# A change to a kernel

A Trainium2 kernel in raw Bass. Each change is traced through the code before it is run; then its result is given, and at the end why.

## The inputs

From the reference program:

~~~python
D_MODEL = 1024
BATCH = 1
SEQ = 256
DEPTH = 1
NORM_EPS = 1e-6
GDN_HEADS = 4
GDN_HEAD_DIM = 128
GDN_WIDTH = GDN_HEADS * GDN_HEAD_DIM
GDN_CONV = 4
GDN_CHUNK = 64
NSA_HEADS = 8
NSA_KV_GROUPS = 2
NSA_GROUP_HEADS = NSA_HEADS // NSA_KV_GROUPS
NSA_HEAD_DIM = 64
NSA_WIDTH = NSA_HEADS * NSA_HEAD_DIM
NSA_KV_WIDTH = NSA_KV_GROUPS * NSA_HEAD_DIM
CMP_BLOCK = 32
CMP_STRIDE = 16
CMP_HIDDEN = 128
SEL_BLOCK = 64
SEL_COUNT = 16
WINDOW = 512
Q_BLOCK = 128
ROPE_THETA = 500000.0
ROPE_DIM = NSA_HEAD_DIM // 4
FORCED_SCORE = 1000.0
NEG_INF = -1e30
FFN_HIDDEN = -(-8 * D_MODEL // (3 * 256)) * 256
IN_SIZES = (3 * GDN_WIDTH, GDN_WIDTH, GDN_HEADS, GDN_HEADS,
            NSA_WIDTH, NSA_KV_WIDTH, NSA_KV_WIDTH, NSA_KV_WIDTH, NSA_KV_WIDTH, NSA_KV_WIDTH, NSA_KV_WIDTH,
            3 * NSA_HEADS, D_MODEL, D_MODEL)
IN_WIDTH = 4 * GDN_WIDTH + 2 * GDN_HEADS + NSA_WIDTH + 6 * NSA_KV_WIDTH + 3 * NSA_HEADS + 2 * D_MODEL
D_MIX = D_MODEL
HEAD_DIM = 64
TOP_K = 2
def setup_inputs(seed=0):
    out = dict(first_inputs(seed))
    for name, value in second_inputs(seed + 1).items():
        if name != "x":
            out[name + "_2"] = value
    return out
def setup_inputs(seed=0):
    import zlib
    import numpy as np
    out = dict(_drawn_inputs(seed))
    spreads = {}
    factors = {'cmp_pos_k': 8.0,
     'cmp_pos_v': 5.399,
     'f_b_in_2': 2.828,
     'f_freq_2': 3.152,
     'norm2_g_2': 3.166,
     'b_group_2': 5.32,
     'b_router_2': 6.145,
     'final_g_2': 2.954}
    for name, (base, spread) in spreads.items():
        noise = np.random.default_rng([zlib.crc32(name.encode()), seed]).standard_normal(out[name].shape)
        drawn = base * np.exp(spread * noise) if base else spread * noise
        out[name] = jnp.asarray(drawn.astype(out[name].dtype))
    for name, factor in factors.items():
        out[name] = (out[name] * factor).astype(out[name].dtype)
    return out
~~~

## The kernel

This version passes the check below. Parts that the changes do not touch are left out, as marked.

~~~python
from contextlib import ExitStack
import concourse.bass as bass
from concourse import mybir
F32 = mybir.dt.float32
I32 = mybir.dt.int32
ALU = mybir.AluOpType
ACT = mybir.ActivationFunctionType
AX_X = mybir.AxisListType.X
P = 128
T = 256
NB = T // P
D = 1024
KT = D // P
H_GDN, DH_GDN = 4, 128
CHUNK = 64
# ... lines 16 to 19 left out
NSA_H, NSA_G, NSA_D = 8, 2, 64
NSA_R = NSA_H // NSA_G
ROPE_HALF = NSA_D // 8
N_HEADS64 = NSA_H + 6 * NSA_G
CMP_BLOCK, CMP_STRIDE = 32, 16
N_CMP = (T - CMP_BLOCK) // CMP_STRIDE + 1
# ... lines 26 to 40 left out
BANK = 512
# ... lines 42 to 46 left out
IDENT, ONES, RANK, CUM, STRICT, LEVEL0 = range(6)
N_LEVEL = 6
DFT_C, DFT_S, CAUSAL, SAME = range(LEVEL0 + N_LEVEL, LEVEL0 + N_LEVEL + 4)
N_SQ = SAME + 1
# ... lines 51 to 61 left out
C_SUM = C_BLK + NSA_H
C_EPS = C_SUM + 2 * NSA_G * N_CMP
C_FIN = C_EPS + 1
C_PICK = C_FIN + KT
N_COLS = C_PICK + N_GRP + N_EXP
R_ALOG, R_DT, R_ONORM = 0, 4, 8
R_FIN1 = R_ONORM + DH_GDN
R_FIN2 = R_FIN1 + D
R_BIAS = R_FIN2 + D
R_IOTA = R_BIAS + N_GRP + N_EXP
# ... lines 72 to 81 stand in the diff
    "ffn_tensor": [("qkv_projected", 2), ("block_made", 35), ("projected", 10), ("plain_made", 2), ("product_made", 7 * (N_FC - 1)), ("down_made", N_FC - 1), ("last_product", 7)],
    "ffn_vector": [("h_sums_ready", 1), ("gated_ready", N_FC), ("low_banks_read", 1)],
    "sums_vector": [("in_sums_ready", 15), ("gu_sums_ready", 3 * (N_FC - 1)), ("dn_sums_ready", N_FC)],
    "copies_scalar": [("main_copied", 15), ("main_out", 3 * (N_FC - 1))],
    "adds_vector": [("blocks_summed", 20), ("gate_summed", 2 * (N_FC - 1))],
    "gate_scalar": [("plain_gate_ready", 1), ("gate_ready", 2 * (N_FC - 1))],
# ... lines 88 to 104 left out
def since(stage, n):
    return PLACE.get(stage, (stage, 0))[1] + n
# ... lines 107 to 114 left out
def spread(ap, axis, n):
    ap = ap.unsqueeze(axis)
    shape = list(ap.shape)
    shape[axis] = n
    return ap.broadcast_to(shape)
def two_layer_program(nc, dram, dump=None):
    with ExitStack() as ctx:
        sig = Signals(nc, ctx)
        def sb(name, *shape, dt=F32):
            return ctx.enter_context(nc.sbuf_tensor("sb_" + name, [P, *shape], dt))[:]
        ps = ctx.enter_context(nc.psum_tensor("ps", [P, 8, BANK], F32))[:]
        ring = sb("ring", SLOTS, 4096)
        squares = sb("squares", N_SQ, P)
        cols = sb("cols", N_COLS)
# ... lines 129 to 132 left out
        own = sb("own", 6, 1024)
        raw = sb("raw", CT, T + TAPS - 1)
        silu_z = sb("silu_z", NB, 512)
        nsa = sb("nsa", NB, N_HEADS64, NSA_D)
# ... lines 137 to 139 left out
        small = sb("small", 512)
        ring_units = ring[:, 4:6, :].rearrange("p s (u n) -> p (s u) n", n=1024)
        unit = [ring_units[:, u, :] for u in range(8)] + [own[:, u, :] for u in range(6)]
        raw_flat = raw.rearrange("p c t -> p (c t)")
        per_head = lambda u: u.rearrange("p (b h n) -> p b h n", b=NB, h=H_GDN)
        convT = ring_units[:, 0:3, :].rearrange("p u (c t) -> p (u c) t", t=T)
        qkT_sq = raw.rearrange("p c t -> p (c t)")[:, 0:2048].rearrange("p (c t) -> p c t", t=T)
        qT = ring_units[:, 0, :].rearrange("p (h b t) -> p b h t", h=H_GDN, b=NB)
# ... lines 148 to 154 stand in the diff
        aT, inv, invT, mid = (per_block(unit[u][:, 0:512]) for u in (9, 10, 11, 13))
        off_of = lambda n: per_block(unit[12][:, 512 * (n % 2):512 * (n % 2) + 512])
        DIAGONAL = (slice(0, CHUNK), slice(CHUNK, P))
        by_half = lambda n: ps[:, 2 + n, :].rearrange("p (b h t) -> p b h t", b=NB, h=H_GDN)
        diag = lambda bank, b: ps[:, bank + b, 0:H_GDN * CHUNK].rearrange("p (h n) -> p h n", h=H_GDN)
        kbg, kd, vb = (per_head(raw_flat[:, u * 1024:(u + 1) * 1024]) for u in range(3))
        uu, wT, vnew = per_head(unit[12]), per_head(unit[13]), per_head(unit[9])
        state = unit[2].rearrange("p (s h n) -> p s h n", s=2, h=H_GDN)
        o_gdn, o_sq = per_head(unit[10]), per_head(unit[11])
        oaT = own[:, 2, :].rearrange("p (h t) -> p h t", t=T)
        piece = lambda n, w: small[:, n:n + w].rearrange("p (b h) -> p b h", b=NB)
        sp_y, sp_m, g_tok, gc, gl = (piece(8 * n, 8) for n in range(5))
        e_last, beta_g, o_ss = (piece(8 * n, 8) for n in range(5, 8))
        pair = lambda bank: ps[:, bank:bank + 2, :].rearrange("p b (h n) -> p b h n", h=H_GDN)
        sq = lambda n: squares[:, n, :]
        ident = sq(IDENT)
        rope = misc[:, 64:704].rearrange("p (i b h d) -> p i b h d", i=2, b=NB, h=N_HEADS64)
# ... lines 172 to 217 left out
        flat_of = lambda t: t.rearrange("p a n -> p (a n)")
# ... lines 219 to 223 left out
        x_spread, x_wide = merge[:, 1, 0, 0:T].rearrange("p (b n) -> p b n", b=NB), merge[:, 0, 0, 0:T]
# ... lines 225 to 261 left out
        filt_norm = small[:, 72:76]
# ... lines 263 to 271 left out
        z_odd = nsa_flat[:, 0:2 * DH2].rearrange("p (c n) -> p c n", n=DH2)
        zF = merge_flat[:, 2048:4096].rearrange("p (s c n) -> p s c n", s=2, c=2)
        prodF = nsa_flat[:, 1024:2048].rearrange("p (s c n) -> p s c n", s=2, c=2)
        cross = gatedT_flat.rearrange("p (s c n) -> p s c n", s=2, c=2)
        specF = hT.rearrange("p k t -> p (k t)").rearrange("p (s c n) -> p s c n", s=2, c=2)
# ... lines 277 to 283 stand in the diff
        wide_scale = small[:, 128:128 + T]
        hyena_bank = lambda n: 4 + (n + 2) % 4
        y_hy = own[:, 1, :].rearrange("p (c t) -> p c t", t=T)
        y_fo = silu_z.rearrange("p b n -> p (b n)").rearrange("p (c t) -> p c t", t=T)
        y_sq_hy, y_sq_fo = m_unit[2], nsa_flat[:, 1024:2048]
# ... lines 289 to 294 left out
        eq_both = small[:, 320:448].rearrange("p (k b e) -> p k b e", k=2, b=NB)
# ... lines 296 to 300 left out
        more, counts, base = vec(564, N_EXP), vec(596, N_EXP), vec(628, N_EXP)
# ... lines 302 to 304 left out
        first, second = vec(1440, NB).rearrange("p (b e) -> p b e", e=1), vec(1442, NB).rearrange("p (b e) -> p b e", e=1)
# ... lines 306 to 342 left out
        def item_steps(pe):
# ... lines 344 to 351 left out
            def turn(bank, part):
# ... lines 353 to 389 left out
        def item_picks(dve, link, par, between=None):
# ... lines 391 to 417 left out
            def link(ins):
                count[0] += 1
                ins.then_inc(sig(name), 1)
                eng.wait_ge(sig(name), count[0])
# ... lines 422 to 434 left out
        def _(sp):
            sp.dma_start(x[:, 0, :], dram["x"][:, 0, :]).then_inc(sig("x0_loaded"), 16)
            sp.dma_start(squares[:, IDENT, :], dram["squares"][:, IDENT, :]).then_inc(sig("ident_loaded"), 16)
            sp.dma_start(cols, dram["cols"]).then_inc(sig("cols_loaded"), 16)
# ... lines 439 to 557 left out
            def load_spare_down(n):
                sp.dma_start(SPARE_DOWN[n], down[:, n * BANK:(n + 1) * BANK]).then_inc(sig("spare_down_loaded"), 16)
# ... lines 560 to 573 left out
            sp.dma_start(hT_flat, down[:, 0:4 * BANK]).then_inc(sig("spare_down_loaded"), 16)
# ... lines 575 to 627 left out
        def _(pool):
# ... lines 629 to 631 left out
            for t in (inv, invT):
                for r in DIAGONAL:
                    pool.tensor_copy(t[r].rearrange("p b h n -> p (b h) n"), spread(ident[r, r], 1, NB * H_GDN)).then_inc(sig("inverse_started"), 1)
# ... lines 635 to 638 left out
        def _(pe):
# ... lines 640 to 648 left out
            def project_block(c, b):
                w = arrived(pe, ("w_in", c)).rearrange("p (k n) -> p k n", n=BANK)
                width = 288 if c == 6 else BANK
                n = 2 * (c - 6) + b
                if n >= 4:
                    pe.wait_ge(sig("projected_out"), n - 3)
                for k in range(KT):
                    m = pe.matmul(ps[:, (n + 2) % 4, 0:width], hT[:, k, b * P:(b + 1) * P], w[:, k, 0:width],
                                  start=(k == 0), stop=(k == KT - 1))
                m.then_inc(sig("projected"), 1)
            def project(c):
                for b in range(NB):
                    project_block(c, b)
# ... lines 662 to 670 left out
            pe.wait_ge(sig("warm_ready"), since("warm_ready", 1))
# ... lines 672 to 682 left out
            for part, tiles in enumerate((range(0, 2), range(2, 4), range(4, KT))):
                if part < 2:
                    pe.wait_ge(sig(f"w_in0_{part}_loaded"), 16)
                else:
                    pe.wait_ge(sig("x_spread"), since("x_spread", 1))
                    for b in range(NB):
                        m = pe.matmul(ps[:, 6, b * P:(b + 1) * P], x_spread[:, b, :], ident, start=True, stop=True)
                    m.then_inc(sig("x_widened"), 1)
# ... lines 691 to 705 left out
            def project_blocks(c):
                summed, copied = 4 * (c - 1), 3 * (c - 1)
                arrived(pe, ("w_in", c))
                if c < 3:
                    a, b = (lambda row, k: in_block(c, k, row)), h_block
                    left, right = in_sums[c], h_right
                else:
                    a, b = (lambda row, k: h_block(k, row)), (lambda k, col: in_block(c, k, col))
                    left, right = h_left, in_sums[c]
                if c == 1:
                    pe.wait_ge(sig("h_scaled"), since("h_scaled", 1))
# ... lines 717 to 724 left out
                block_product(c, 0, left[:, 1], right[:, 1], False)
                block_product(c, 2, left[:, 0], right[:, 0], True)
                pe.wait_ge(sig("in_sums_ready"), since("in_sums_ready", copied + 2))
                pe.wait_ge(sig("main_copied"), since("main_copied", copied + 2))
                block_product(c, 0, left[:, 2], right[:, 2], False)
                pe.wait_ge(sig("in_sums_ready"), since("in_sums_ready", copied + 3))
                pe.wait_ge(sig("blocks_summed"), since("blocks_summed", summed + 1))
                block_product(c, 1, a(1, 1), right[:, 3], True)
                block_product(c, 3, left[:, 3], b(1, 1), True)
            for c in IN_BLOCKS:
                project_blocks(c)
            pe.wait_ge(sig("main_copied"), since("main_copied", 3 * len(IN_BLOCKS)))
            project_block(6, 0)
            pe.wait_ge(sig("blocks_summed"), since("blocks_summed", 4 * len(IN_BLOCKS)))
            project_block(6, 1)
# ... lines 740 to 768 stand in the diff
                pe.wait_ge(sig(done), since(done, 1))
                for b in range(NB):
                    for h in range(H_GDN):
                        m = pe.transpose(pair(4 + 2 * n)[:, b, h, :], src[:, b, h, :], ident)
                m.then_inc(sig("kv_turned"), 1)
            project_block(9, 1)
            pe.wait_ge(sig("kd_ready"), since("kd_ready", 1))
            def attention_step(t):
                if t == 0:
                    pe.wait_ge(sig("roped"), since("roped", 1))
                    for s in range(2):
                        for g in range(NSA_G):
                            for b in range(NB):
                                for l2 in range(2):
                                    at = (2 * s + g) * P + b * CHUNK
                                    m = pe.matmul(ps[l2 * NSA_D:(l2 + 1) * NSA_D, 7, at:at + CHUNK], nsa[:, b, 8 + 2 * s + g, :],
# ... lines 785 to 803 left out
                elif t == 3:
                    pe.wait_ge(sig("nsa_const_loaded"), 48)
# ... lines 806 to 850 left out
            def job_turn(q):
# ... lines 852 to 855 left out
                else:
                    pe.wait_ge(sig("projected_out"), 9)
# ... lines 858 to 870 left out
            pe.wait_ge(sig("projected_out"), 8)
# ... lines 872 to 933 left out
            pe.wait_ge(sig("o_copied"), since("o_copied", 1))
# ... lines 935 to 1010 left out
            def gate_up_plain():
# ... lines 1012 to 1014 left out
                for c in range(4):
# ... lines 1016 to 1018 left out
                    if c == 0:
                        pe.wait_ge(sig("x2_spread"), since("x2_spread", 1))
                        for b in range(NB):
                            wide = pe.matmul(ps[:, 2, b * P:(b + 1) * P], spread_scale[:, b, :], ident, start=True, stop=True)
# ... lines 1023 to 1233 left out
            pe.matmul(ps[:, 3, 32:64], sq(ONES), chosen[:, 0, :], start=False, stop=True).then_inc(sig("ranks_made"), 1)
# ... lines 1235 to 1276 left out
            def last_item(par, n):
# ... lines 1278 to 1291 left out
                for i in range(2):
                    pe.wait_ge(sig(f"last_down{i}_loaded"), 16)
                    item_down(ITEM_SLOTS[par][2], 1 - i, slice(i, i + 1)).then_inc(sig("last_down_made"), 1)
# ... lines 1295 to 1334 left out
        def _(act):
            link = chain(act, "act_chain")
            def root(values, ready, n, done):
                act.wait_ge(sig(ready), since(ready, n))
                act.activation(values, values, ACT.Sqrt).then_inc(sig(done), 1)
            for b in range(NB):
                act.wait_ge(sig(f"x{b}_loaded"), 16)
                act.activation(merge[:, b, 1, :], x[:, b, :], ACT.Square, accum_out=stat[:, b:b + 1]).then_inc(sig("x_squared"), 1)
            act.wait_ge(sig("x_squared"), since("x_squared", NB))
            act.wait_ge(sig("cols_loaded"), 16)
            act.activation(stat[:, 0:NB], stat[:, 0:NB], ACT.Sqrt, bias=cols[:, C_EPS:C_EPS + 1], scale=1.0 / D).then_inc(sig("x_root"), 1)
            act.wait_ge(sig("x_widened"), since("x_widened", 1))
            act.activation(x_wide, ps[:, 6, 0:T], ACT.Copy).then_inc(sig("x_wide_ready"), 1)
            for c in IN_BLOCKS:
                for j, after in enumerate((1, 3, 5)):
# ... lines 1350 to 1352 left out
                    act.activation(in_part[j], in_bank(c, 0), ACT.Copy).then_inc(sig("main_copied"), 1)
                if c == 3:
                    act.wait_ge(sig("blocks_summed"), since("blocks_summed", 12))
                    act.activation(flat_of(silu_z), flat_of(silu_z), ACT.Silu)
# ... lines 1357 to 1359 left out
            act.wait_ge(sig("conv_ready"), since("conv_ready", 1))
            link(act.activation(convT.rearrange("p c t -> p (c t)"), convT.rearrange("p c t -> p (c t)"), ACT.Silu))
            act.activation(qkT_sq.rearrange("p c t -> p (c t)"), convT[:, 0:8, :].rearrange("p c t -> p (c t)"),
                           ACT.Square).then_inc(sig("qk_squared"), 1)
            flat = nsa.rearrange("p b h d -> p b (h d)")
            for b in range(NB):
                act.wait_ge(sig("projected"), since("projected", 1 + b))
# ... lines 1367 to 1385 stand in the diff
            act.activation(e_last, e_last, ACT.Exp)
            act.activation(beta_g, gc, ACT.Exp).then_inc(sig("decays_ready"), 1)
            merge_gates(8, 14)
            def attention_step(t):
                if t == 0:
                    for b in range(NB):
                        act.wait_ge(sig("nq_turned"), since("nq_turned", b + 1))
                        act.activation(nqT[:, :, b * P:(b + 1) * P], ps[:, 4 + b, :].rearrange("p (r t) -> p r t", t=P), ACT.Copy)\
                           .then_inc(sig("nq_ready"), 1)
                    act.wait_ge(sig("nk_turned"), since("nk_turned", 1))
                    act.activation(nkT.rearrange("p s t -> p (s t)"), ps[:, 6, :], ACT.Copy).then_inc(sig("nk_ready"), 1)
                elif t == 1:
                    act.wait_ge(sig("hid_made"), since("hid_made", 1))
                    act.activation(hid_part, ps[:, 4, 0:P], ACT.Copy).then_inc(sig("hid_ready"), 1)
# ... lines 1400 to 1404 left out
                elif t == 5:
                    act.wait_ge(sig("s_cmp_ready"), 1)
                    act.activation(p_cmp, p_cmp, ACT.Exp, scale=float(NSA_D) ** -0.5).then_inc(sig("exp_cmp_ready"), 1)
                elif t == 6:
                    act.wait_ge(sig("p_cmp_turned"), 1)
                    act.activation(p_cmpT.rearrange("p b t -> p (b t)"), ps[:, 7, 0:256], ACT.Copy).then_inc(sig("p_cmpT_ready"), 1)
# ... lines 1411 to 1428 left out
            for n in range(N_LEVEL):
                for b in range(NB if n else 0):
                    act.wait_ge(sig("mid_made"), NB * (n - 1) + b + 1)
                    act.activation(mid[:, b], diag(0, b), ACT.Copy).then_inc(sig("mid_ready"), 1)
                if n == 4:
                    act.wait_ge(sig("projected"), since("projected", 9))
                    act.activation(merge[:, 0, 1, BANK:], ps[:, 6, :], ACT.Copy).then_inc(sig("projected_out"), 1)
                attention_step(2 * n)
                attention_step(2 * n + 1)
            for b in range(NB):
                act.wait_ge(sig("uw_made"), b + 1)
                act.wait_ge(sig("inverse_ready"), NB * (N_LEVEL - 1) + b + 1)
                act.activation(uu[:, b], pair(0)[:, b], ACT.Copy).then_inc(sig("uw_ready"), 1)
            act.wait_ge(sig("uw_made"), NB + 1)
            for n, r in enumerate(DIAGONAL):
                act.activation(wT[:, :, :, r], by_half(n), ACT.Copy).then_inc(sig("uw_ready"), 1)
# ... lines 1445 to 1447 left out
            act.activation(o_gdn, pair(2), ACT.Copy).then_inc(sig("o_copied"), 1)
            act.wait_ge(sig("o_copied"), since("o_copied", 1))
            act.activation(o_sq, o_gdn, ACT.Square).then_inc(sig("o_squared"), 1)
# ... lines 1451 to 1455 left out
            act.activation(oaT.rearrange("p h (b t) -> p b h t", b=NB), pair(0), ACT.Copy).then_inc(sig("oa_ready"), 1)
            for t in range(OUTPUTS_TURNED, FILL_STEPS):
                attention_step(t)
            act.wait_ge(sig("projected_out"), 9)
            act.activation(merge[:, 0, 1, BANK:], merge[:, 0, 1, BANK:], ACT.Sigmoid).then_inc(sig("projected_out"), 1)
            act.wait_ge(sig("projected"), since("projected", 10))
            act.activation(merge[:, 1, 1, BANK:], ps[:, 3, :], ACT.Sigmoid).then_inc(sig("projected_out"), 1)
# ... lines 1463 to 1466 left out
            def merged_out(b):
                for half in range(2):
                    n = 2 * b + half
                    act.wait_ge(sig("merge_turned"), since("merge_turned", n + 1))
                    act.activation(hT[:, 4 * half:4 * half + 4, b * P:(b + 1) * P],
                                   ps[:, n, :].rearrange("p (k t) -> p k t", t=P), ACT.Copy).then_inc(sig("mergedT_ready"), 1)
# ... lines 1473 to 1475 left out
            def x2_square(b):
                act.wait_ge(sig("x2_summed"), since("x2_summed", 2 * b + 2))
                act.activation(merge[:, 1, 1, :], x[:, b, :], ACT.Square, accum_out=stat[:, b:b + 1]).then_inc(sig("x2_squared"), 1)
                act.wait_ge(sig("x2_squared"), since("x2_squared", b + 1))
# ... lines 1480 to 1488 left out
            act.activation(stat[:, 0:NB], stat[:, 0:NB], ACT.Sqrt, bias=cols[:, C_EPS:C_EPS + 1], scale=1.0 / D).then_inc(sig("row_root"), 1)
            act.wait_ge(sig("x2_widened"), since("x2_widened", 1))
            act.activation(wide_scale, ps[:, 2, 0:T], ACT.Copy).then_inc(sig("x2_wide_ready"), 1)
            act.wait_ge(sig("plain_scaled"), 1)
            act.activation(gated[0].rearrange("p i t -> p (i t)"), gated[0].rearrange("p i t -> p (i t)"), ACT.Silu).then_inc(sig("plain_gate_ready"), 1)
            for n in range(1, N_FC):
                made, summed = 7 * (n - 1), 2 * (n - 1)
                for j, after in enumerate((1, 3, 5)):
                    act.wait_ge(sig("product_made"), since("product_made", made + after))
                    act.activation(gu_part_of(n, j), made_half(n, 0), ACT.Copy).then_inc(sig("main_out"), 1)
# ... lines 1499 to 1503 left out
            for src, ready, total in ((x[:, 0, :], 1, 0), (x[:, 1, :], 2, 1), (merge[:, 0, 0, :], 3, 4), (merge[:, 1, 0, :], 4, 5)):
# ... lines 1505 to 1508 left out
                if ready == 2:
                    act.wait_ge(sig("kernF_made"), since("kernF_made", 1))
                    act.activation(kern_odd, ps[:, 2:4, :], ACT.Copy).then_inc(sig("kern_odd_ready"), 1)
# ... lines 1512 to 1514 left out
            for b in range(NB):
                act.activation(x[:, b, :], merge[:, b, 0, :], ACT.Copy, scale=stat[:, b:b + 1]).then_inc(sig("x3_ready"), 1)
            act.wait_ge(sig("scale_spread"), since("scale_spread", 1))
            for b in range(NB):
                act.wait_ge(sig("four_projected"), since("four_projected", b + 1))
                act.activation(u_four[:, b, :], ps[:, 4 + b, :], ACT.Copy, scale=stat[:, 8 + b:9 + b]).then_inc(sig("four_ready"), 1)
            act.wait_ge(sig("scale_wide"), since("scale_wide", 1))
            act.activation(wide_scale, ps[:, 3, 0:T], ACT.Copy).then_inc(sig("scale_ready"), 1)
            for ct in range(NHT):
                act.wait_ge(sig("four1_made"), since("four1_made", ct + 1))
                act.activation(four1[:, ct, :], ps[:, ct, 0:T], ACT.Copy).then_inc(sig("four1_ready"), 1)
            act.wait_ge(sig("four2_made"), since("four2_made", 1))
            cosines = ps[:, 0:2, :].rearrange("p b (c t) -> p (b c) t", t=T)[:, :, 0:N_COS]
            act.activation(four_even, cosines, ACT.Copy).then_inc(sig("four_even_ready"), 1)
            act.activation(y_fo[:, :, 0:N_COS:T // 2], cosines[:, :, 0:N_COS:T // 2], ACT.Copy).then_inc(sig("four_even_ready"), 1)
# ... lines 1530 to 1533 left out
            act.activation(root_fo, root_fo, ACT.Sqrt).then_inc(sig("fo_root"), 1)
            for b in range(NB):
                act.wait_ge(sig("z_turned"), since("z_turned", b + 1))
                act.activation(z_tok[:, b, :], ps[:, 4 + b, :], ACT.Copy).then_inc(sig("z_tok_ready"), 1)
# ... lines 1538 to 1540 left out
            for f in range(2):
                act.wait_ge(sig("zF_made"), since("zF_made", f + 1))
                act.activation(z_odd[:, f, :], ps[:, 4 + f, :], ACT.Copy).then_inc(sig("z_odd_ready"), 1)
# ... lines 1544 to 1548 left out
            act.activation(root_hy, root_hy, ACT.Sqrt).then_inc(sig("hy_root"), 1)
# ... lines 1550 to 1562 left out
            act.activation(stat[:, 0:NB], stat[:, 0:NB], ACT.Sqrt, bias=cols[:, C_EPS:C_EPS + 1], scale=1.0 / D).then_inc(sig("row_root"), 1)
            for b in range(NB):
                act.wait_ge(sig("logitsT_made"), since("logitsT_made", b + 1))
                act.activation(logitsT[:, b, :], ps[:, 5 - b, 0:P], ACT.Copy).then_inc(sig("logitsT_ready"), 1)
            act.wait_ge(sig("ex_ready"), since("ex_ready", 1))
            act.activation(ex, ex, ACT.Exp).then_inc(sig("ex_out"), 1)
            for b in range(NB):
                act.activation(xn[:, b, :], x[:, b, :], ACT.Copy, scale=stat[:, b:b + 1]).then_inc(sig("xn_ready"), 1)
            def silu_gate():
                return act.activation(silu_g.rearrange("p (c h s) -> p c h s", c=2, h=2), by_tile(ps[:, 3, 0:256])[:, :, 0:2, :], ACT.Silu)
            def rows_part_out(n):
                act.wait_ge(sig("gathered"), n + 1)
                act.activation(rows_part, ps[:, 0, 0:256], ACT.Copy).then_inc(sig("rows_part_ready"), 1)
            def silu_table():
                act.activation(stat[:, 15:16], cols[:, C_EPS:C_EPS + 1], ACT.Silu)
            def item_out(n, last=False):
                act.wait_ge(sig("item_gu_made"), n + 1)
                act.activation(gu_part, ps[:, 2, 0:256], ACT.Copy).then_inc(sig("gu_part_ready"), 1)
# ... lines 1581 to 1584 left out
                if not last:
                    act.wait_ge(sig("item_down_made"), n + 1)
                    act.activation(down_part, ps[:, 1, Q_COLS:2 * Q_COLS], ACT.Copy).then_inc(sig("down_out"), 1)
# ... lines 1588 to 1610 left out
            act.activation(stat[:, 0:NB], stat[:, 0:NB], ACT.Sqrt, bias=cols[:, C_EPS:C_EPS + 1], scale=1.0 / D).then_inc(sig("row_root"), 1)
            act.wait_ge(sig("last_scale_ready"), 1)
            act.wait_ge(sig("last_gained"), 2)
            for half in range(2):
                part = x[:, 0, half * BANK:(half + 1) * BANK]
                act.activation(part, part, ACT.Copy, scale=stat[:, 0:1]).then_inc(sig("out_scalar"), 1)
        @block.vector
        def _(dve):
# ... lines 1619 to 1628 left out
            def h_out(n):
                b, half = n // 2, n % 2
                dve.wait_ge(sig("x_turned"), since("x_turned", n + 1))
                dve.tensor_tensor(h_raw[:, 4 * half:4 * half + 4, b * P:(b + 1) * P], ps[:, n, :].rearrange("p (k t) -> p k t", t=P),
                                  spread(cols[:, C_MIX + 4 * half:C_MIX + 4 * half + 4], 2, P), ALU.mult).then_inc(sig("h_ready"), 1)
            dve.memset(zeros, 0.0).then_inc(sig("warm_ready"), 1)
# ... lines 1635 to 1637 left out
            dve.wait_ge(sig("x_root"), since("x_root", 1))
            link(dve.reciprocal(stat[:, 0:NB], stat[:, 0:NB]))
            dve.tensor_copy(x_spread, spread(stat[:, 0:NB], 2, P)).then_inc(sig("x_spread"), 1)
# ... lines 1641 to 1679 left out
            dve.wait_ge(sig("x_wide_ready"), since("x_wide_ready", 1))
# ... lines 1681 to 1684 left out
            ins.then_inc(sig("h_scaled"), 1)
            dve.wait_ge(sig("h_scaled"), since("h_scaled", 1))
# ... lines 1687 to 1695 left out
            def conv_step(group, k):
                for ct in range(4 * group, 4 * group + 4):
                    tap = cols[:, C_CONV + k * CT + ct:C_CONV + k * CT + ct + 1]
                    src = raw[:, ct, k:k + T]
                    if k == 0:
                        ins = dve.tensor_scalar(convT[:, ct, :], src, tap, None, ALU.mult)
                    else:
                        ins = dve.scalar_tensor_tensor(convT[:, ct, :], src, tap, convT[:, ct, :], ALU.mult, ALU.add)
                if (group, k) == (2, TAPS - 1):
# ... lines 1705 to 1710 stand in the diff
                    for j in (0, 2):
                        ins = left_sums(h_left, lambda row, k: h_block(k, row), j)
                    link(ins)
                    link(left_sums(h_left, lambda row, k: h_block(k, row), 1))
                    link(left_sums(h_left, lambda row, k: h_block(k, row), 3))
                made, copied = 7 * (c - 1), 3 * (c - 1)
                one, two, three = (as_home(c, part) for part in in_part)
                bank = lambda j: as_home(c, in_bank(c, j))
# ... lines 1719 to 1732 left out
                dve.tensor_tensor(in_home(c, 0, 0), one, bank(1), ALU.add).then_inc(sig("blocks_summed"), 1)
# ... lines 1734 to 1737 left out
                link(dve.tensor_tensor(two, two, bank(2), ALU.add))
# ... lines 1739 to 1741 left out
                dve.tensor_tensor(in_home(c, 1, 1), three, bank(2), ALU.add).then_inc(sig("blocks_summed"), 1)
                dve.wait_ge(sig("block_made"), since("block_made", made + 6))
                dve.tensor_tensor(in_home(c, 1, 0), three, bank(1), ALU.add).then_inc(sig("blocks_summed"), 1)
                dve.wait_ge(sig("block_made"), since("block_made", made + 7))
                dve.tensor_tensor(in_home(c, 0, 1), two, bank(3), ALU.add).then_inc(sig("blocks_summed"), 1)
                conv_meanwhile(3)
            dve.wait_ge(sig("blocks_summed"), since("blocks_summed", 4 * len(IN_BLOCKS)))
            dve.wait_ge(sig("projected_out"), 2)
            dve.wait_ge(sig("rows_loaded"), 16)
# ... lines 1751 to 1770 stand in the diff
                for h in range(H_GDN):
# ... lines 1772 to 1790 stand in the diff
            link(dve.tensor_tensor(flat(decayT), flat(decayT), spread(sq(CUM), 1, NB * H_GDN), ALU.mult))
            link(dve.tensor_tensor(flat(decay_strict), flat(decayT), spread(sq(STRICT), 1, NB * H_GDN), ALU.mult))
            dve.wait_ge(sig("kk_ready"), since("kk_ready", 1))
            for r in DIAGONAL:
                ins = dve.tensor_tensor(aT[r], pair(4)[r, :, :, r], decay_strict[r, :, :, r], ALU.mult)
            ins.then_inc(sig("a_ready"), 1)
# ... lines 1797 to 1803 stand in the diff
                dve.tensor_tensor(kbg[:, b], pair(4)[:, b], spread(beta_g[:, b], 2, P), ALU.mult)
                dve.tensor_tensor(kd[:, b], pair(4)[:, b], spread(e_last[:, b], 2, P), ALU.mult)
            dve.wait_ge(sig("kv_turned"), since("kv_turned", 2))
            for b in range(NB):
                ins = dve.tensor_tensor(vb[:, b], pair(6)[:, b], spread(beta[:, b], 2, P), ALU.mult)
            ins.then_inc(sig("kd_ready"), 1)
            dve.wait_ge(sig("inverse_started"), 4)
            z_gained = silu_z.rearrange("p b (h n) -> p (b h) n", h=H_GDN)
            dve.tensor_tensor(z_gained, z_gained, spread(rows[:, R_ONORM:R_ONORM + P], 1, NB * H_GDN), ALU.mult)
            gates = lambda b, kind: ctl[:, b, 0:24].rearrange("p (h k) -> p h k", k=3)[:, :, kind]
            mx, total = (soft[:, n:n + 16].rearrange("p (b h) -> p b h", b=NB) for n in (64, 80))
            def attention_step(t):
                if t == 0:
# ... lines 1817 to 1826 left out
                    dve.memset(unit[7][:, 0:64], 0.0).then_inc(sig("hid_zeroed"), 1)
# ... lines 1828 to 1837 left out
                elif t == 4:
# ... lines 1839 to 1845 left out
                    dve.tensor_tensor(p_cmp, p_cmp, spread(mx, 3, CMP_STRIDE), ALU.subtract).then_inc(sig("s_cmp_ready"), 1)
# ... lines 1847 to 1866 left out
            def job_maxima(q):
# ... lines 1868 to 1879 left out
                dve.tensor_scalar(mine, mine, -float(NSA_D) ** -0.5, None, ALU.mult).then_inc(sig("maxima_ready"), 1)
# ... lines 1881 to 1898 left out
            def level_off(n, b):
                dve.tensor_tensor(off_of(n)[:, b], aT[:, b], spread(sq(LEVEL0 + n)[:, 0:CHUNK], 1, H_GDN), ALU.mult).then_inc(sig("off_ready"), 1)
            for n in range(N_LEVEL):
# ... lines 1902 to 1905 left out
                for b in range(NB):
# ... lines 1907 to 1913 left out
                    dve.tensor_tensor(invT[:, b], invT[:, b], diag(0, b) if n else off_of(0)[:, b], ALU.subtract).then_inc(sig("inverse_ready"), 1)
# ... lines 1915 to 1918 left out
            for c in range(N_CHUNK):
# ... lines 1920 to 1922 left out
                if c < N_CHUNK - 1:
# ... lines 1924 to 1938 left out
                    dve.tensor_tensor(vnew[rows_to, to], uu[rows_to, to], ps[rows_to, 0, :].rearrange("p (h n) -> p h n", h=H_GDN),
                                      ALU.subtract).then_inc(sig("vnew_ready"), 1)
                attention_step(2 * N_LEVEL + 2 * c + 1)
            attention_step(2 * (N_LEVEL + N_CHUNK))
            dve.wait_ge(sig("o_copied"), since("o_copied", 1))
            z_heads = silu_z.rearrange("p b (h n) -> p b h n", h=H_GDN)
            dve.tensor_tensor(z_heads, o_gdn, z_heads, ALU.mult)
            dve.wait_ge(sig("o_squared"), since("o_squared", 1))
            link(dve.tensor_reduce(o_ss, o_sq, AX_X, ALU.add))
            dve.tensor_scalar(o_ss, o_ss, 1.0 / DH_GDN, EPS, ALU.mult, ALU.add).then_inc(sig("o_mean"), 1)
# ... lines 1949 to 1966 left out
            def h2_out(b, half):
                dve.wait_ge(sig("x2_turned"), since("x2_turned", 2 * b + half + 1))
                dve.tensor_tensor(h2_raw[:, 4 * half:4 * half + 4, b * P:(b + 1) * P], ps[:, 4 + 2 * b + half, :].rearrange("p (k t) -> p k t", t=P),
                                  spread(cols[:, C_FFN + 4 * half:C_FFN + 4 * half + 4], 2, P), ALU.mult).then_inc(sig("h2_ready"), 1)
# ... lines 1971 to 2130 left out
            root1, root2, scale = stat[:, 0:NB], stat[:, 4:4 + NB], stat[:, 8:8 + NB]
# ... lines 2132 to 2401 left out
def _constants(np):
    i = np.arange(P)
    sq = np.zeros((N_SQ, P, P), np.float32)
    same = i[:, None] // CHUNK == i[None, :] // CHUNK
    sq[IDENT] = np.eye(P)
    sq[CUM] = same & (i[:, None] <= i[None, :])
    sq[SAME] = same
    sq[STRICT] = same & (i[:, None] < i[None, :])
# ... lines 2410 to 2415 left out
    sq[ONES] = 1
# ... lines 2417 to 2420 left out
        sq[DFT_C, s, s] = np.cos(ang)
        sq[DFT_S, s, s] = -np.sin(ang)
    sq[CAUSAL] = np.where(i[None, :] <= i[:, None], 0, NEG)
    sq[RANK] = i[:, None] < i[None, :]
# ... lines 2425 to 2433 left out
    both = np.concatenate([np.cos(wt)[:, 0:N_COS], np.sin(wt)[:, 1:N_SIN + 1]], 1) / np.sqrt(T * NSA_D)
# ... lines 2435 to 2445 left out
    rope = np.zeros((2, T, N_HEADS64, ROPE_HALF), f32)
    rope[0] = 1
# ... lines 2448 to 2452 left out
    add = np.where(vis > 0, 0, NEG)
# ... lines 2454 to 2456 left out
def _layout(np, x):
    f = lambda n: np.asarray(x[n], np.float32)
    feat = lambda v: v.reshape(-1, P).T
    tiles = lambda w: w.reshape(w.shape[0] // P, P, w.shape[1]).transpose(1, 0, 2)
# ... lines 2461 to 2464 left out
    cols = np.concatenate([w[:, :a], w[:, a + ctl:kv], w[:, kv:kv + 3 * NSA_H], w[:, a:a + ctl],
# ... lines 2466 to 2482 left out
    add = ((i[:, None] // 64 == to // n_blocks) & (i[:, None] % 32 == to % n_blocks)).astype(np.float32)
    pos = [f(n)[0].reshape(CMP_A, P).T for n in ("cmp_pos_k", "cmp_pos_v")]
    one = np.ones((P, 2), np.float32)
    one[0, 1] = 0
# ... lines 2487 to 2491 left out
    row = np.concatenate([f("gdn_a_log")[0], f("gdn_dt_bias")[0], f("gdn_out_norm_gain")[0], f("final_norm_gain"),
                          f("final_g_2"), f("b_group_2")[0], f("b_router_2")[0].reshape(-1),
                          np.arange(64, dtype=np.float32), np.arange(N_EXP, dtype=np.float32) - 1000])
# ... lines 2495 to 2516 left out
~~~

## The check

Each version is built for the chip and then run in the instruction-level simulator with its race detector on. The run must end, and the outputs must be finite and agree with the reference within bounds. A version can fail by a data race, a semaphore race, a deadlock, NaN or inf, wrong values, a read of memory that it has not written, or a refusal by the build. The simulator fills memory that was never written with NaN and refuses most reads of bytes that still belong to an earlier tile.

## Change 1, to the kernel above

~~~diff
--- before.py
+++ after.py
@@ -72,10 +72,10 @@
 R_BIG = R_IOTA + 64
 N_ROWS = R_BIG + N_EXP
 SHARED = {
-    "delta_vector": [("warm_ready", 1), ("x_spread", 1), ("h_scaled", 1), ("conv_ready", 1), ("y_ready", 1), ("g_spread", 2), ("gc_read", 1), ("kb_ready", 1), ("gc_out", 1), ("roped", 1),
+    "delta_vector": [("warm_ready", 1), ("x_spread", 1), ("h_scaled", 1), ("conv_ready", 1), ("y_ready", 1), ("norms_inverse", 1), ("norms_read", 1), ("g_spread", 2), ("gc_read", 1), ("roped", 1), ("kb_ready", 1), ("gc_out", 1),
         ("a_ready", 1), ("qk_ready", 1), ("kd_ready", 1), ("o_mean", 1), ("o_normed", 1), ("x2_spread", 1), ("h2_scaled", 1)],
-    "delta_scalar": [("x_squared", 2), ("x_root", 1), ("x_wide_ready", 1), ("qk_squared", 1), ("softplus_ready", 1), ("norms_ready", 1), ("exp_gc_ready", 1), ("decays_ready", 1), ("o_copied", 1), ("o_squared", 1), ("x2_squared", 2), ("x2_wide_ready", 1)],
-    "delta_tensor": [("x_widened", 1), ("qk_summed", 1), ("gc_ready", 1), ("kk_ready", 1), ("kv_turned", 2), ("x2_widened", 1)],
+    "delta_scalar": [("x_squared", 2), ("x_root", 1), ("x_wide_ready", 1), ("qk_squared", 1), ("norms_ready", 1), ("softplus_ready", 1), ("g_ready", 1), ("exp_gc_ready", 1), ("decays_ready", 1), ("o_copied", 1), ("o_squared", 1), ("x2_squared", 2), ("x2_wide_ready", 1)],
+    "delta_tensor": [("x_widened", 1), ("qk_summed", 1), ("norms_spread", 1), ("gc_ready", 1), ("g_widened", 1), ("kk_ready", 1), ("kv_turned", 2), ("x2_widened", 1)],
     "rows_normed": [("x2_summed", 4)],
     "rows_turned": [("x_turned", 4), ("merge_turned", 4), ("x2_turned", 4), ("x3_turned", 4), ("x4_turned", 4)],
     "rows_ready": [("h_ready", 4), ("h2_ready", 4), ("h3_ready", 4), ("h4_ready", 2)],
@@ -148,7 +148,10 @@
         kT = ring_units[:, 1, :].rearrange("p (h b t) -> p b h t", h=H_GDN, b=NB)
         vT = ring_units[:, 2, :].rearrange("p (h b t) -> p b h t", h=H_GDN, b=NB)
         kbT, qgT = per_head(unit[3]), per_head(unit[4])
-        g_lhs, beta_lhs = per_head(unit[5]), per_head(unit[6])
+        quarter = lambda n: slice(32 * n, 32 * n + 32)
+        norms = own[:, 4, 0:BANK]
+        g_tall, beta_tall = (unit[5][:, n * T:(n + 1) * T].rearrange("p (b h n) -> p b h n", b=NB, h=H_GDN) for n in range(2))
+        g_rows = unit[6][:, 0:2 * T].rearrange("p (i b t) -> p i b t", i=2, b=NB)
         decay_strict, qk_decay = per_head(unit[5]), per_head(unit[6])
         decayT, exp_gc = per_head(unit[7]), per_head(unit[8])
         per_block = lambda u: u.rearrange("p (b h n) -> p b h n", b=NB, h=H_GDN)
@@ -277,7 +280,6 @@
         kern_odd = gatedT_flat.rearrange("p (f n) -> p f n", n=DH2)
         by_sign = lambda part: kernF[:, 2 * part:2 * part + 2]
         paired = lambda v: v.rearrange("p (t b) -> p b t", b=NB)
-        quarter = lambda ct: slice(32 * ct, 32 * ct + 32)
         def four2_of(part, ct, n):
             return ps[:, 2 * part + ct // 2, (ct % 2) * T:(ct % 2) * T + n]
         spread_scale = merge[:, :, 1, 0:P]
@@ -740,29 +742,39 @@
             pe.wait_ge(sig("squares_loaded"), 16)
             pe.wait_ge(sig("qk_squared"), since("qk_squared", 1))
             for n in range(4):
-                m = pe.matmul(ps[:, 4 + n, :], sq(ONES), qkT_sq[:, 2 * n:2 * n + 2, :].rearrange("p c t -> p (c t)"),
+                m = pe.matmul(ps[quarter(n), 4, :], sq(ONES)[:, 0:32], qkT_sq[:, 2 * n:2 * n + 2, :].rearrange("p c t -> p (c t)"),
                               start=True, stop=True)
             m.then_inc(sig("qk_summed"), 1)
             project_block(7, 0)
+            pe.wait_ge(sig("norms_inverse"), since("norms_inverse", 1))
+            for n in range(4):
+                m = pe.matmul(ps[:, 4 + n, :], sq(ONES)[quarter(n), :], norms[quarter(n), :], start=True, stop=True)
+            m.then_inc(sig("norms_spread"), 1)
+            project_block(7, 1)
+            pe.wait_ge(sig("norms_read"), since("norms_read", 1))
             pe.wait_ge(sig("g_spread"), since("g_spread", 2))
-            pe.wait_ge(sig("norms_ready"), since("norms_ready", 1))
-            for b in range(NB):
-                for h in range(H_GDN):
-                    pe.matmul(pair(4)[:, b, h, :], g_lhs[:, b, h, :], sq(CUM), start=True, stop=True)
-                    pe.matmul(pair(6)[:, b, h, :], beta_lhs[:, b, h, :], ident, start=True, stop=True)
-            pe.wait_ge(sig("projected_out"), 2)
+            for b in range(NB):
+                for i, (tall, right) in enumerate(((g_tall, sq(CUM)), (beta_tall, ident))):
+                    pe.matmul(ps[:, 4, i * T + b * P:i * T + (b + 1) * P], tall[:, b].rearrange("p h n -> p (h n)"), right, start=True, stop=True)
             gt = g_tok.rearrange("p b h -> p (b h)")
-            pe.matmul(ps[:, 2, 0:8], sq(CUM), gt, start=True, stop=True)
-            pe.matmul(ps[:, 2, 8:16], sq(SAME), gt, start=True, stop=True).then_inc(sig("gc_ready"), 1)
-            project_block(7, 1)
+            pe.matmul(ps[:, 5, 0:8], sq(CUM), gt, start=True, stop=True)
+            pe.matmul(ps[:, 5, 8:16], sq(SAME), gt, start=True, stop=True).then_inc(sig("gc_ready"), 1)
+            project_block(8, 0)
+            pe.wait_ge(sig("g_ready"), since("g_ready", 1))
             pe.wait_ge(sig("gc_read"), since("gc_read", 1))
-            project(8)
+            for turn in range(H_GDN):
+                for n in range(4):
+                    i, b, h = n // 2, n % 2, (n + turn) % H_GDN
+                    m = pe.matmul(ps[:, 4 + n, h * P:(h + 1) * P], sq(ONES)[quarter(h), :], g_rows[quarter(h), i, b, :], start=True, stop=True)
+            m.then_inc(sig("g_widened"), 1)
+            project_block(8, 1)
             pe.wait_ge(sig("kb_ready"), since("kb_ready", 1))
             pe.wait_ge(sig("gc_out"), since("gc_out", 1))
             for b in range(NB):
                 for h in range(H_GDN):
-                    pe.matmul(pair(4)[:, b, h, :], kT[:, b, h, :], kbT[:, b, h, :], start=True, stop=True)
-                    m = pe.matmul(pair(6)[:, b, h, :], kT[:, b, h, :], qT[:, b, h, :], start=True, stop=True)
+                    for first, right in ((4, kbT), (6, qT)):
+                        for r in DIAGONAL:
+                            m = pe.matmul(pair(first)[r, b, h, r], kT[:, b, h, r], right[:, b, h, r], start=True, stop=True)
             m.then_inc(sig("kk_ready"), 1)
             project_block(9, 0)
             for n, (src, done) in enumerate(((kT, "a_ready"), (vT, "qk_ready"))):
@@ -1367,19 +1379,20 @@
                 act.activation(flat[:, b, 1024:1280], ps[:, 2 + b, 0:256], ACT.Copy)
                 act.activation(ctl[:, b, 0:28], ps[:, 2 + b, 256:284], ACT.Sigmoid)
                 act.activation(ctl[:, b, 28:32], ps[:, 2 + b, 284:288], ACT.Copy).then_inc(sig("projected_out"), 1)
+            act.wait_ge(sig("qk_summed"), since("qk_summed", 1))
+            act.activation(norms, ps[:, 4, :], ACT.Sqrt, bias=cols[:, C_EPS:C_EPS + 1]).then_inc(sig("norms_ready"), 1)
             act.wait_ge(sig("y_ready"), since("y_ready", 1))
             link(act.activation(sp_m, sp_y, ACT.Abs))
             link(act.activation(sp_m, sp_m, ACT.Exp, scale=-1.0))
             link(act.activation(sp_m, sp_m, ACT.Ln, bias=1.0))
             act.activation(small[:, 64:68], rows[:, R_ALOG:R_ALOG + 4], ACT.Exp).then_inc(sig("softplus_ready"), 1)
-            act.wait_ge(sig("qk_summed"), since("qk_summed", 1))
-            act.activation(flat_of(own[:, 4:6, :]), ps[:, 4:8, :].rearrange("p u n -> p (u n)"), ACT.Sqrt, bias=cols[:, C_EPS:C_EPS + 1])\
-               .then_inc(sig("norms_ready"), 1)
             def merge_gates(first, end):
                 for n in range(first, end):
                     branch, half, b = (n - 8) // 4, (n - 8) // 2 % 2, n % 2
                     columns_out(n, merge[:, b, branch, half * BANK:(half + 1) * BANK], ACT.Sigmoid).then_inc(sig("projected_out"), 1)
             act.wait_ge(sig("gc_ready"), since("gc_ready", 1))
+            act.activation(g_rows.rearrange("p i b t -> p (i b t)"), ps[:, 4, :], ACT.Copy, scale=1.0 / 32).then_inc(sig("g_ready"), 1)
+            act.wait_ge(sig("g_widened"), since("g_widened", 1))
             act.activation(exp_gc.rearrange("p b h n -> p b (h n)"), ps[:, 4:6, :], ACT.Exp).then_inc(sig("exp_gc_ready"), 1)
             act.wait_ge(sig("gc_out"), since("gc_out", 1))
             link(act.activation(decayT.rearrange("p b h n -> p (b h n)"), decayT.rearrange("p b h n -> p (b h n)"), ACT.Exp))
@@ -1705,6 +1718,20 @@
                     ins.then_inc(sig("conv_ready"), 1)
                 else:
                     link(ins)
+            def rope_rows():
+                dve.wait_ge(sig("nsa_const_loaded"), 48)
+                dve.wait_ge(sig("projected_out"), 2)
+                tmp = [own[:, 4:6, :].rearrange("p u n -> p (u n)")[:, 320 * n:320 * n + 320]
+                       .rearrange("p (b h d) -> p b h d", b=NB, h=N_HEADS64) for n in range(4)]
+                for b in range(NB):
+                    x1, x2 = nsa[:, b, :, 0:ROPE_HALF], nsa[:, b, :, ROPE_HALF:2 * ROPE_HALF]
+                    dve.tensor_tensor(tmp[0][:, b], x1, rope[:, 0, b], ALU.mult)
+                    dve.tensor_tensor(tmp[1][:, b], x2, rope[:, 1, b], ALU.mult)
+                    dve.tensor_tensor(tmp[2][:, b], x2, rope[:, 0, b], ALU.mult)
+                    link(dve.tensor_tensor(tmp[3][:, b], x1, rope[:, 1, b], ALU.mult))
+                    dve.tensor_tensor(x1, tmp[0][:, b], tmp[1][:, b], ALU.subtract)
+                    ins = dve.tensor_tensor(x2, tmp[2][:, b], tmp[3][:, b], ALU.add)
+                ins.then_inc(sig("roped"), 1)
             dve.wait_ge(sig("raw_padded"), 1)
             for c in IN_BLOCKS:
                 if c == 2:
@@ -1751,20 +1778,24 @@
             dve.wait_ge(sig("squares_loaded"), 16)
             dve.tensor_tensor(sp_y, ctl[:, :, 28:32], spread(rows[:, R_DT:R_DT + 4], 1, NB), ALU.add).then_inc(sig("y_ready"), 1)
             dve.wait_ge(sig("y_ready"), since("y_ready", 1))
+            dve.wait_ge(sig("norms_ready"), since("norms_ready", 1))
+            dve.reciprocal(norms, norms).then_inc(sig("norms_inverse"), 1)
+            dve.wait_ge(sig("norms_spread"), since("norms_spread", 1))
+            wide = lambda bank: ps[:, bank:bank + 2, :].rearrange("p u (c t) -> p (u c) t", t=T)
+            dve.scalar_tensor_tensor(convT[:, 0:4, :], convT[:, 0:4, :], float(DH_GDN) ** -0.5 / 32, wide(4), ALU.mult, ALU.mult)
+            dve.scalar_tensor_tensor(convT[:, 4:8, :], convT[:, 4:8, :], 1.0 / 32, wide(6), ALU.mult, ALU.mult).then_inc(sig("norms_read"), 1)
+            dve.wait_ge(sig("norms_read"), since("norms_read", 1))
             dve.wait_ge(sig("softplus_ready"), since("softplus_ready", 1))
             link(dve.scalar_tensor_tensor(sp_y, sp_y, 0.0, sp_m, ALU.max, ALU.add))
             link(dve.scalar_tensor_tensor(g_tok, sp_y, -1.0, spread(small[:, 64:68], 1, NB), ALU.mult, ALU.mult))
-            dve.tensor_copy(g_lhs, spread(g_tok, 3, P)).then_inc(sig("g_spread"), 1)
+            dve.tensor_copy(g_tall, spread(g_tok, 3, 32)).then_inc(sig("g_spread"), 1)
             beta = ctl[:, :, 24:28]
-            dve.tensor_copy(beta_lhs, spread(beta, 3, P)).then_inc(sig("g_spread"), 1)
+            dve.tensor_copy(beta_tall, spread(beta, 3, 32)).then_inc(sig("g_spread"), 1)
             dve.wait_ge(sig("gc_ready"), since("gc_ready", 1))
-            link(dve.tensor_copy(small[:, 24:40], ps[:, 2, 0:16]))
+            link(dve.tensor_copy(small[:, 24:40], ps[:, 5, 0:16]))
             dve.tensor_tensor(e_last, gl, gc, ALU.subtract).then_inc(sig("gc_read"), 1)
-            rs = own[:, 4:6, :].rearrange("p u (c t) -> p (u c) t", t=T)
-            dve.wait_ge(sig("norms_ready"), since("norms_ready", 1))
-            link(dve.reciprocal(rs, rs))
-            dve.scalar_tensor_tensor(convT[:, 0:4, :], convT[:, 0:4, :], float(DH_GDN) ** -0.5, rs[:, 0:4, :], ALU.mult, ALU.mult)
-            link(dve.tensor_tensor(convT[:, 4:8, :], convT[:, 4:8, :], rs[:, 4:8, :], ALU.mult))
+            rope_rows()
+            dve.wait_ge(sig("g_widened"), since("g_widened", 1))
             dve.tensor_tensor(kbT, kT, pair(6), ALU.mult).then_inc(sig("kb_ready"), 1)
             dve.wait_ge(sig("exp_gc_ready"), since("exp_gc_ready", 1))
             for b in range(NB):
@@ -1772,19 +1803,6 @@
                     ins = dve.tensor_scalar(decayT[:, b, h, :], pair(4)[:, b, h, :], gc[:, b, h:h + 1], 0.0,
                                             ALU.subtract, ALU.min)
             ins.then_inc(sig("gc_out"), 1)
-            dve.wait_ge(sig("nsa_const_loaded"), 48)
-            dve.wait_ge(sig("projected_out"), 2)
-            tmp = [own[:, 4:6, :].rearrange("p u n -> p (u n)")[:, 320 * n:320 * n + 320]
-                   .rearrange("p (b h d) -> p b h d", b=NB, h=N_HEADS64) for n in range(4)]
-            for b in range(NB):
-                x1, x2 = nsa[:, b, :, 0:ROPE_HALF], nsa[:, b, :, ROPE_HALF:2 * ROPE_HALF]
-                dve.tensor_tensor(tmp[0][:, b], x1, rope[:, 0, b], ALU.mult)
-                dve.tensor_tensor(tmp[1][:, b], x2, rope[:, 1, b], ALU.mult)
-                dve.tensor_tensor(tmp[2][:, b], x2, rope[:, 0, b], ALU.mult)
-                link(dve.tensor_tensor(tmp[3][:, b], x1, rope[:, 1, b], ALU.mult))
-                dve.tensor_tensor(x1, tmp[0][:, b], tmp[1][:, b], ALU.subtract)
-                ins = dve.tensor_tensor(x2, tmp[2][:, b], tmp[3][:, b], ALU.add)
-            ins.then_inc(sig("roped"), 1)
             dve.wait_ge(sig("decays_ready"), since("decays_ready", 1))
             dve.tensor_tensor(qgT, qT, exp_gc, ALU.mult)
             flat = lambda u: u.rearrange("p b h n -> p (b h) n")
@@ -1797,7 +1815,9 @@
             dve.wait_ge(sig("a_ready"), since("a_ready", 1))
             for b in range(NB):
                 dve.tensor_tensor(off_of(0)[:, b], aT[:, b], spread(sq(LEVEL0)[:, 0:CHUNK], 1, H_GDN), ALU.mult).then_inc(sig("off_ready"), 1)
-            dve.tensor_tensor(qk_decay, pair(6), decayT, ALU.mult).then_inc(sig("qk_ready"), 1)
+            for r in DIAGONAL:
+                ins = dve.tensor_tensor(qk_decay[r, :, :, r], pair(6)[r, :, :, r], decayT[r, :, :, r], ALU.mult)
+            ins.then_inc(sig("qk_ready"), 1)
             link(dve.tensor_tensor(beta_g, beta_g, beta, ALU.mult))
             dve.wait_ge(sig("kv_turned"), since("kv_turned", 1))
             for b in range(NB):
~~~

### Trace

1. Hunks in order.
- SHARED: adds norms_inverse, norms_read (delta_vector), g_ready (delta_scalar), norms_spread, g_widened (delta_tensor); roped and norms_ready move earlier.
- Views: `norms` = own[:,4,0:512]; `g_tall`, `beta_tall` = unit[5][:,0:256], [256:512]; `g_rows` = unit[6][:,0:512]; `quarter` moves up.
- The old `quarter` is deleted.
- PE: sums of squares into quadrants of bank 4; row-tile spread into banks 4-7; g/beta rows into bank 4, gc into bank 5; widening into banks 4-7; diagonal-only kk/qk; project_block(7,1), (8,0), (8,1) move.
- ACT: Sqrt of bank 4 earlier; new Copy of bank 4 into g_rows; Exp waits g_widened.
- DVE: rope_rows becomes a function called after gc_read; reciprocal on norms; convT scaled from PSUM; gc read from bank 5; qk_decay diagonal only.

2. Shared counters. DVE issues y_ready, norms_inverse, norms_read, g_spread twice, gc_read, roped, kb_ready, gc_out, a_ready, qk_ready. ACT issues norms_ready, softplus_ready, g_ready, exp_gc_ready, decays_ready. PE issues qk_summed, norms_spread, gc_ready, g_widened, kk_ready. All three match the lists. The Trainium skill (PSUM — Partial Sum Buffer) gives ScalarE and VectorE queues as strict FIFO and has matmuls complete in program order, so each count has one meaning.

3. Cycle of waits? project_block index n = 2(c-6)+b waits projected_out ≥ n-3 from n=4. (7,0), (7,1) are n=2,3, no wait, banks 0,1. (8,0) is n=4, needs 1, bank 2; (8,1) needs 2, bank 3; (9,0) needs 3, given by merge_gates after gc_out. ACT gives 1 and 2 before its Sqrt. Chain: qk_summed, norms_ready, norms_inverse, norms_spread, norms_read, g_spread, gc_ready, g_ready and gc_read, g_widened, kb_ready and exp_gc_ready, gc_out, kk_ready. y_ready precedes the DVE wait for norms_ready, and ACT waits for it only after the Sqrt. The chain runs forward only.

4. Norms. Matmul n: lhsT 128×32 ones, output partitions 32n..32n+31, 512 columns: column tiles on different quadrants, legal. All 128 partitions of bank 4 are written before the Sqrt. Spread n: lhsT and rhs both start at partition 32n, K=32, output bank 4+n, one bank per row tile. The sum is 32 equal copies, cancelled by `/ 32` and `1.0 / 32`. wide(4) is banks 4,5 = channels 0..3, wide(6) channels 4..7. Is bank 4 overwritten under the Sqrt? `pe.wait_ge(norms_inverse)` follows norms_ready. One PSUM input per DVE instruction. Values agree with the old `rs`.

5. g rows. `tall[:, b]` is 128 tokens × (4×32); output partition 32h+n holds cumulative g of head h, columns i*256+b*128, up to 512. This matches g_rows "(i b t)". PE waits norms_read before overwriting banks 4,5. g_spread 2 covers both copies and, through the link, g_tok. ACT reads bank 4 while DVE reads bank 5: different banks. PE waits g_ready and gc_read before widening. unit[5], unit[6] held g_lhs, beta_lhs written by DVE at the same point; the ACT write of g_rows comes after gc_ready, hence after g_spread.

6. Widening loop by hand, h = (n+turn)%4.
- turn 0: banks 4,5,6,7 from row tiles 0,1,2,3.
- turn 1: tiles 1,2,3,0.
- turn 2: tiles 2,3,0,1.
- turn 3: tiles 3,0,1,2.
Bank 4+n has i=n//2, b=n%2, so pair(4)[:,b,h] is gc and pair(6)[:,b,h] is beta; all 16 blocks are written, and the 1/32 scale cancels the 32 copies. Each has start=True on its own columns, so cleared bits harm nothing.
Are writes to one bank from different row tiles ordered? Bank 4 receives `ps[:, 4, 0:128]` from partitions 0..31, then four instructions later `ps[:, 4, 128:256]` from partitions 32..63, each over all four output quadrants. No wait and no increment stands inside the loop; the only increment is `m.then_inc(g_widened)` on the last one. The Trainium skill (PSUM — Partial Sum Buffer) says different row tiles cannot access the same bank at once, that software must synchronise them, and that two such writes raised the collision error even though matmuls are issued in order. The Trainium skill (TensorE: Matmul & The Clock Gate) has row-tiled matmuls run concurrently, starting about 4 ns apart. Does the rotation separate them? Turn 1, n=0 uses tile 1 and queues behind turn 0, n=1 on that tile, but nothing ties its start to the completion of turn 0, n=0 on tile 0, the earlier writer of bank 4. In-order completion bounds the ends, not the overlap. The rotation spaces the writes in time without ordering them. Bank 4 gets tiles 0,1,2,3 this way, and banks 5, 6, 7 likewise: an unordered same-bank pair from different row tiles.
The earlier spread of step 4 is separated from these by norms_read, g_ready and gc_read.

7. Readers of the widened banks. ACT Exp reads 4:6 after g_widened; DVE reads pair(6) meanwhile, then waits exp_gc_ready before pair(4). The kk matmuls wait kb_ready and gc_out. No two engines share a bank there.

8. rope_rows. tmp spans own[:,4:6] columns 0..1279, over `norms`. Last reader of norms is the PE spread; DVE waited norms_spread, and its reciprocal finished before that. Both removed waits, nsa_const_loaded 48 and projected_out 2, reappear in the function. The old same-engine link after the convT scale is replaced by `dve.wait_ge(norms_read)`. The removed PE wait projected_out 2 guarded bank 2 for gc; bank 2 is now first written by (8,0), which needs 1, the read of bank 2+0. Bank 3 needs 2. Closed by those waits.

9. Diagonal kk/qk. lhsT 128×64, rhs 128×64, output partitions 0..63 or 64..127: column tiles, full rows. aT reads diagonals only. Off-diagonal bank bytes keep gc and beta, and qk_decay now reads only `pair(6)[r, :, :, r]`. Off-diagonal qk_decay is unwritten by DVE: h 0,1 of b=0 hold g_rows, the rest older ring data. Its reader is in lines left out, so this is not decided.

10. Overwrites of unit[5], unit[6]. decay_strict is written after decays_ready, qk_decay after kk_ready; the PE readers of g_tall and g_rows finished before gc_ready and g_widened, both awaited by DVE.

11. Weighing. Counts, waits, shapes and values close. The fault in step 6 sits in straight-line PE code, present on every schedule, and is met before any use of qk_decay; the possible wrong values of step 9 rest on unprinted lines and come later. The forecast is a PSUM bank conflict between row tiles in the widening loop, with some chance that the spacing is accepted and the run passes.

Verdict before the run: it fails with a data race (chance of passing: 36 in 100).

### Result

The version failed with a data race.

~~~text
PsumBankConflict: PSUM bank conflict (core 0): PE WRITE(ps) and the earlier PE WRITE(ps) both use PSUM bank 4, partitions 0-31, and nothing orders them: the earlier instruction is PE instruction #306 and engine PE is only synchronized with PE instructions through #297. PSUM collision: two Tensor Engine matmuls from different row tiles (stationary operands at SBUF partitions 0 and 32, tiling mode 32x128) write the same PSUM bank quadrant (partitions 0-127 and 0-127) without ordering. The PE array runs different row tiles of one tiling mode concurrently; on trn2 this is NRT error 1004 (PSUM_COLLISION) at 4 or more fp32 columns per matmul and silently wrong sums at 1-2 columns.
Prior Instruction I-702 :  PE Matmult wait:S[delta_vector]>=10 out=[dt.float32@ps_set+2048:[[4096, 128], [1, 128]]] in=[dt.float32@sb_ring_set+22528:[[28672, 32], [1, 128]], dt.float32@sb_squares_set+128:[[1920, 32], [1, 128]]] start_tensor_calc=True stop_tensor_calc=True tile_size=(32, 128) tile_position=(0, 0) 
Current Instruction I-706 :  PE Matmult out=[dt.float32@ps_set+2176:[[4096, 128], [1, 128]]] in=[dt.float32@sb_ring_set+940032:[[28672, 32], [1, 128]], dt.float32@sb_squares_set+61568:[[1920, 32], [1, 128]]] start_tensor_calc=True stop_tensor_calc=True tile_size=(32, 128) tile_position=(32, 0) 
~~~

## Trying a fix

Step 6 found this fault. I-702 is turn 0, n=0 and I-706 turn 1, n=0: row tiles 0 and 32, both writing bank 4. A repair can supply PE with a completion wait between turns; within a turn the four banks differ.

~~~diff
--- before.py
+++ after.py
@@ -76,5 +76,5 @@
         ("a_ready", 1), ("qk_ready", 1), ("kd_ready", 1), ("o_mean", 1), ("o_normed", 1), ("x2_spread", 1), ("h2_scaled", 1)],
     "delta_scalar": [("x_squared", 2), ("x_root", 1), ("x_wide_ready", 1), ("qk_squared", 1), ("norms_ready", 1), ("softplus_ready", 1), ("g_ready", 1), ("exp_gc_ready", 1), ("decays_ready", 1), ("o_copied", 1), ("o_squared", 1), ("x2_squared", 2), ("x2_wide_ready", 1)],
-    "delta_tensor": [("x_widened", 1), ("qk_summed", 1), ("norms_spread", 1), ("gc_ready", 1), ("g_widened", 1), ("kk_ready", 1), ("kv_turned", 2), ("x2_widened", 1)],
+    "delta_tensor": [("x_widened", 1), ("qk_summed", 1), ("norms_spread", 1), ("gc_ready", 1), ("g_widened", 4), ("kk_ready", 1), ("kv_turned", 2), ("x2_widened", 1)],
     "rows_normed": [("x2_summed", 4)],
     "rows_turned": [("x_turned", 4), ("merge_turned", 4), ("x2_turned", 4), ("x3_turned", 4), ("x4_turned", 4)],
@@ -764,8 +764,10 @@
             pe.wait_ge(sig("gc_read"), since("gc_read", 1))
             for turn in range(H_GDN):
+                if turn:
+                    pe.wait_ge(sig("g_widened"), since("g_widened", turn))
                 for n in range(4):
                     i, b, h = n // 2, n % 2, (n + turn) % H_GDN
                     m = pe.matmul(ps[:, 4 + n, h * P:(h + 1) * P], sq(ONES)[quarter(h), :], g_rows[quarter(h), i, b, :], start=True, stop=True)
-            m.then_inc(sig("g_widened"), 1)
+                m.then_inc(sig("g_widened"), 1)
             project_block(8, 1)
             pe.wait_ge(sig("kb_ready"), since("kb_ready", 1))
@@ -1393,5 +1395,5 @@
             act.wait_ge(sig("gc_ready"), since("gc_ready", 1))
             act.activation(g_rows.rearrange("p i b t -> p (i b t)"), ps[:, 4, :], ACT.Copy, scale=1.0 / 32).then_inc(sig("g_ready"), 1)
-            act.wait_ge(sig("g_widened"), since("g_widened", 1))
+            act.wait_ge(sig("g_widened"), since("g_widened", H_GDN))
             act.activation(exp_gc.rearrange("p b h n -> p b (h n)"), ps[:, 4:6, :], ACT.Exp).then_inc(sig("exp_gc_ready"), 1)
             act.wait_ge(sig("gc_out"), since("gc_out", 1))
@@ -1796,5 +1798,5 @@
             dve.tensor_tensor(e_last, gl, gc, ALU.subtract).then_inc(sig("gc_read"), 1)
             rope_rows()
-            dve.wait_ge(sig("g_widened"), since("g_widened", 1))
+            dve.wait_ge(sig("g_widened"), since("g_widened", H_GDN))
             dve.tensor_tensor(kbT, kT, pair(6), ALU.mult).then_inc(sig("kb_ready"), 1)
             dve.wait_ge(sig("exp_gc_ready"), since("exp_gc_ready", 1))
~~~

Each turn now ends with an increment on its last matmul, and the next turn waits for it, so every earlier write to a bank has completed. The shared list counts four, which shifts kk_ready and later stages, and both readers wait for the fourth. All increments stay on PE, so the counts keep one meaning. The remaining risk is a fault hidden so far, chiefly a left-out reader of the off-diagonal part of qk_decay; it weighs less than the closed ordering. Chance of passing: 85 in 100.

The patched version passed the check.

The patch cures the fault: the run confirms that the turn waits order the reported pair and the later ones; the patched version was not run on a chip. It gives up the overlap between turns and orders slightly more than each bank needs, since a bank's next write depends only on its own previous one. An increment on each matmul, with a wait before the next write to the same bank, would order each bank alone; this was not tried. The forecast's risk about `qk_decay` guessed at left-out lines.

## Why change 1 failed

Two row tiles of one tiling mode may not write one bank quadrant at once, and software must order them: the message and the page cited in step 6 agree. Disjoint columns do not help. Before the change, `g_lhs` and `beta_lhs` entered full-height matmuls over all 128 rows, so no second row tile existed.

On a chip (not run), an overlap of these 128-column writes raises error 1004, by both sources.

The trace in hindsight. Step 6 decided it and named the reported pair. The message settles the closing doubt: spacing by rotation is not accepted as ordering.

Step 9 is false in "h 0,1 of b=0 hold g_rows, the rest older ring data": `g_rows` spans 512 columns of `unit[6]`, and `per_head` gives 128 per head, so it covers all four heads of b=0.

Step 9 also rested on left-out readers of `qk_decay`. The patched version keeps the diagonal-only write, and that doubt caused no failure in the simulator.

To carry over. When a change adds matmuls whose operands start at partitions 0, 32, 64 and 96, list for each PSUM bank which row tiles write it. Two row tiles of one tiling mode that write one bank quadrant can collide unless a wait or an explicit drain holds the later write until the earlier one has completed, even on disjoint columns and several instructions apart.
